# A change to a kernel

A Trainium2 kernel in raw Bass. Each change is traced through the code before it is run; then its result is given, and at the end why.

## The inputs

From the reference program:

~~~python
D_MODEL = 1024
BATCH = 1
SEQ = 512
DEPTH = 2
DEC_BATCH = 8
DEC_SEQ = 1
PAST_LEN = 256
PAGE_SIZE = 128
D_PLE = 256
N_AB_LAYERS = (DEPTH + 1) // 2
N_C_LAYERS = DEPTH // 2
H_A = 8
HD_A = 64
D_A = H_A * HD_A
D_B = D_MODEL - D_A
CONV_B = 3
D_RNN = D_MODEL
N_BLK_C = 8
BS_C = D_RNN // N_BLK_C
CONV_C = 4
LRU_C = 8.0
D_FF = 2816
Q_BLOCK = 128
N_NORMS = 7
EPS = 1e-6
NEG = -1e30
D_IN_AB = 3 * D_A + H_A + 3 * D_B
AB_SPLITS = (D_A, 2 * D_A, 3 * D_A, 3 * D_A + H_A, 3 * D_A + H_A + D_B, 3 * D_A + H_A + 2 * D_B)
kernel_name = 'fox_conv_rglru_hybrid_step'
~~~

The reference program's inputs, by name, type and shape:

~~~text
x_prompt: float32 [1, 512, 1024]
x_sample: float32 [8, 1, 1024]
p_prompt: float32 [2, 1, 512, 256]
p_sample: float32 [2, 8, 1, 256]
cache_k: float32 [20, 1, 128, 8, 64]
cache_v: float32 [20, 1, 128, 8, 64]
cache_logf: float32 [20, 1, 128, 8]
state_conv_b: float32 [8, 1, 2, 512]
state_conv_c: float32 [8, 1, 3, 1024]
state_h_c: float32 [8, 1, 1024]
page_table: int32 [8, 2]
norms: float32 [2, 7, 1024]
ffn1_wi: float32 [2, 1024, 5632]
ffn1_wo: float32 [2, 2816, 1024]
ffn2_wi: float32 [2, 1024, 5632]
ffn2_wo: float32 [2, 2816, 1024]
ple_w_pe: float32 [2, 256, 1024]
ple_w_pg: float32 [2, 1024, 1024]
ab_w_in: float32 [1, 1024, 3080]
ab_b_f: float32 [1, 8]
ab_conv_w: float32 [1, 3, 512]
ab_w_out: float32 [1, 1024, 1024]
c_w_in: float32 [1, 1024, 2048]
c_conv_w: float32 [1, 4, 1024]
c_conv_b: float32 [1, 1024]
c_w_rg: float32 [1, 8, 128, 128]
c_b_rg: float32 [1, 1024]
c_w_ig: float32 [1, 8, 128, 128]
c_b_ig: float32 [1, 1024]
c_lam: float32 [1, 1024]
c_w_out: float32 [1, 1024, 1024]
~~~

## The kernel

This version passes the check below. Parts that the changes do not touch are left out, as marked.

~~~python
import math
from contextlib import ExitStack
import numpy as np
import concourse.bass as bass
from concourse import mybir
F32 = mybir.dt.float32
F32R = mybir.dt.float32r
I32 = mybir.dt.int32
ALU = mybir.AluOpType
ACT = mybir.ActivationFunctionType
AXX = mybir.AxisListType.X
P = 128
D = 1024
KC = D // P
SEQ, DEC = 512, 8
TOK = SEQ + DEC
HALF = TOK // 2
DEPTH = 2
D_FF = 2816
FT = D_FF // P
HID = (12, FT - 12)
HEADS, HD = 8, 64
AC = HEADS * HD // P
D_A = HEADS * HD
CB, CC = 3, 4
LRU_C = 8.0
PLE_K = 256 // P
PAGES, PAGE = 2, 128
PAST = PAGES * PAGE
BH = DEC * HEADS
NN = 7
EPS = 1e-6
NEG = -1e30
QB = SEQ // P
ACCS = 4
UNIT = 2048
RING = 4
STEPS = DEC * PAGES // RING
PARAMS = {}
# ... lines 40 to 45 left out
N_PARAMS = _at
IDENT, MASK, SAME_B, TO_BH, TO_ROWS = 0, P, 2 * P, 2 * P + DEC, 2 * P + DEC + BH
N_CONST = TO_ROWS + AC * P
def decode_step(h):
    return ["dec_s2", "dec_s3", "dec_t", "dec_p", "dec_o0", "dec_o1", "dec_o2", "dec_o3"][h]
B_TILES = {4: [0, 1], 5: [2], 6: [3]}
MIX_HEAD = 7
class Plan:
    def __init__(self):
        self.job, self.units, self.unit, self.last_of, self.size = {}, [], {}, {}, 0
    def add_job(self, name, unit=None):
        self.job[name] = len(self.job)
        if unit is not None:
            self.last_of[unit] = name
    def add_unit(self, name, what):
        size = what[3] * sum(b - a for a, b in what[4])
        self.unit[name] = len(self.units)
        self.units.append((name, self.size, size, what))
        self.size += P * size
    def refills(self):
        return {job: self.unit[u] + 2 for u, job in self.last_of.items() if self.unit[u] + 2 < len(self.units)}
def col(i, n=1):
    return (i * P, (i + n) * P)
def make_plan():
    pl = Plan()
    def first_group(s, tiles, units):
        pl.add_job(f"{s}.pre")
        for n in range(3):
            pl.add_job(f"{s}.{tiles[n]}", units[n // 2])
        pl.add_job(f"{s}.{tiles[3]}", units[1])
    def out_tiles(s, what, k, ks, tag=""):
        for m in range(KC):
            pl.add_unit(f"{s}.out{tag}{m}", (*what, k, ks, [col(m)]))
            pl.add_job(f"{s}.out{tag}{m}", f"{s}.out{tag}{m}")
    def out_pairs(s, what):
        for m in range(0, KC, 2):
            pl.add_unit(f"{s}.out{m}", (*what, 0, KC, [col(m, 2)]))
            pl.add_job(f"{s}.out{m}", f"{s}.out{m}")
            pl.add_job(f"{s}.out{m + 1}", f"{s}.out{m}")
    def ffn(s, name, layer):
        if s % 4:
            pl.add_job(f"{s}.post")
        for half, k0 in enumerate((0, HID[0])):
            for j in range(k0, k0 + HID[half]):
                pl.add_unit(f"{s}.in{j}", (name + "_wi", layer, 0, KC, [col(j), col(FT + j)]))
            if half == 0:
                first_group(s, ["g0", "u0", "g1", "u1"], [f"{s}.in0", f"{s}.in1"])
            for j in range(k0 + 2 * (half == 0), k0 + HID[half]):
                pl.add_job(f"{s}.g{j}", f"{s}.in{j}")
                pl.add_job(f"{s}.u{j}", f"{s}.in{j}")
            out_tiles(s, (name + "_wo", layer), k0, HID[half], "ab"[half])
# ... lines 97 to 153 left out
        def pair(kind, m):
            pl.add_job(f"{s}.{kind}{m}", f"{s}.{kind}{m}")
            pl.add_job(f"{s}.{kind}{m + 1}", f"{s}.{kind}{m}")
        def gates(m):
            pl.add_unit(f"{s}.ri{m}", ("c_w_ri", 0, 0, 1, [col(2 * m, 4)]))
            for n in (m, m + 1):
                pl.add_job(f"{s}.r{n}", f"{s}.ri{m}")
                pl.add_job(f"{s}.i{n}", f"{s}.ri{m}")
        def gate(m):
            pl.add_unit(f"{s}.gt{m}", ("c_w_in", 0, 0, KC, [col(m, 2)]))
            pair("gt", m)
# ... lines 165 to 184 left out
PLAN = make_plan()
SUBS = 4 * DEPTH
POSTS = [s for s in range(SUBS) if s % 4]
IS_FFN = lambda s: s % 2 == 0
S_AB, S_C = 1, 5
def trunk(nc, weights, params_d, const_d, x_d, p_d, kpages_d, vpages_d, lfpages_d, table_d,
          y_o, k_o, v_o, logf_o, cx_o, cbstate_o, xr_o, ccstate_o, h_o):
    J, U = PLAN.job, PLAN.unit
    REFILL = PLAN.refills()
# ... lines 194 to 196 left out
    with ctx:
        def sb(name, shape, dt=F32):
            return ctx.enter_context(nc.sbuf_tensor(name, shape, dt))
        def sem(name):
            return ctx.enter_context(nc.semaphore(name))
        def overlay(*groups):
            made, most = [], 0
            for group in groups:
                with ExitStack() as own:
                    made += [own.enter_context(nc.sbuf_tensor(n, s, dt)) for n, s, dt in group]
                    most = max(most, sum(4 * math.prod(s[1:]) for _, s, _ in group))
            sb("under_" + groups[0][0][0], [P, (most + 63) // 4])
            return made
# ... lines 210 to 219 left out
        one = sb("one", [P, 1])
        eps = sb("eps", [P, 1])
        table_use = sb("table_use", [P, 1])
        rs_pre = sb("rs_pre", [P, TOK])
        rs_post = sb("rs_post", [P, TOK])
        xsum = sb("xsum", [P, TOK])
        ysum = sb("ysum", [P, TOK])
        xsq = [sb(f"xsq{i}", [P, TOK]) for i in range(2)]
        ysq = [sb(f"ysq{i}", [P, TOK]) for i in range(2)]
        t = [sb(f"t{i}", [P, TOK]) for i in range(2)]
        lru = sb("lru", [P, 4 * KC])
        xr_tail = sb("xr_tail", [P, KC, CC - 1 + DEC])
        y, ring, v_tok, xi = overlay(
            [("y", [P, KC, TOK], F32)],
            [("ring", [P, RING, D_A], F32), ("v_tok", [P, QB, D_A], F32)],
            [("xi", [P, KC, TOK], F32)])
        (hid_hi, hid_lo, gs0, gs1, us0, us1,
         p_raw, p_hi, p_lo, sig,
         q, k, v, conv, sc, pt, ckb, logf, ch, cq, nmx, den, rden, cx_tail,
         ch_hi, ch_lo, qbd, kqbd, sT, dlf, dch, ds, dsn, pT, onew, dnmx, dden, dtmp,
         lru_a, lru_v, gt, xc_hi, xc_lo) = overlay(
            [("hid_hi", [P, HID[0], TOK], F32R), ("hid_lo", [P, HID[0], TOK], F32R),
             ("gs0", [P, TOK], F32), ("gs1", [P, TOK], F32), ("us0", [P, TOK], F32), ("us1", [P, TOK], F32)],
            [("p_raw", [P, PLE_K, TOK], F32), ("p_hi", [P, PLE_K, TOK], F32R), ("p_lo", [P, PLE_K, TOK], F32R),
             ("sig", [P, KC, TOK], F32)],
            [("q", [P, AC, TOK], F32), ("k", [P, AC, TOK], F32), ("v", [P, AC, TOK], F32),
             ("conv", [P, AC, TOK], F32), ("sc", [P, QB, SEQ], F32), ("pt", [P, QB, SEQ], F32),
             ("ckb", [P, SEQ], F32), ("logf", [HEADS, TOK], F32), ("ch", [HEADS, SEQ], F32),
             ("cq", [P, QB, HEADS], F32), ("nmx", [P, QB], F32), ("den", [P, QB], F32), ("rden", [P, QB], F32),
             ("cx_tail", [P, AC, CB - 1 + DEC], F32),
             ("ch_hi", [HEADS, SEQ], F32R), ("ch_lo", [HEADS, SEQ], F32R), ("qbd", [P, DEC, AC, 2], F32), ("kqbd", [P, DEC, AC, 2], F32), ("sT", [P, PAGES * BH], F32),
             ("dlf", [BH, PAST + 1], F32), ("dch", [BH, PAST + 1], F32), ("ds", [BH, PAST + 1], F32),
             ("dsn", [BH, DEC], F32), ("pT", [P, PAGES * BH], F32), ("onew", [P, AC, DEC], F32),
             ("dnmx", [BH, 1], F32), ("dden", [BH, 1], F32), ("dtmp", [BH, DEC], F32)],
            [("lru_a", [P, KC, TOK], F32), ("lru_v", [P, KC, TOK], F32), ("gt", [P, KC, TOK], F32),
             ("xc_hi", [P, 4, TOK], F32R), ("xc_lo", [P, 4, TOK], F32R)])
        gs, us = [gs0, gs1], [us0, us1]
        ident_r = sb("ident_r", [HEADS, HEADS], F32R)
        table = sb("table", [1, DEC * PAGES], I32)
        ident = const[:, IDENT:IDENT + P]
        mask = const[:, MASK:MASK + P]
        same_b = const[0:BH, SAME_B:SAME_B + DEC]
        to_bh = const[0:HEADS, TO_BH:TO_BH + BH]
        to_rows = const[0:BH, TO_ROWS:TO_ROWS + AC * P]
        acc = [ctx.enter_context(nc.psum_tensor(f"acc{i}", [P, 2, 512], F32)) for i in range(ACCS)]
        def par(name, i=0, n=1, parts=P):
            at = PARAMS[name][0] + i
            return params[0:parts, at:at + n]
        def gain(s, which, c, scaled=False):
            src = half_norm if scaled else params
            at = ((s // 4) * NN + which) * KC + c
            return src[:, at:at + 1]
        def pre_gain(s, c):
            return gain(s, (0, 2, 4, 6)[s % 4], c)
        def post_gain(s, c):
            return gain(s, (None, 1, 3, 5)[s % 4], c, scaled=IS_FFN(s - 1))
        def mixed_of(c, early, late):
            return early[:, c, :] if c < 4 else late[:, c, :]
        def cols(ap, half):
            return ap[:, half * HALF:(half + 1) * HALF]
        def two(ap):
            return ap.rearrange("p (a n) -> p a n", a=2)
        def acc_of(name):
            return acc[J[name] % ACCS]
        def tile_of(j):
            return acc[j % ACCS][:, :, 0:HALF]
        in_x = [sem(f"in_x{c}") for c in range(KC)]
        in_params, in_const, in_table = sem("in_params"), sem("in_const"), sem("in_table")
        raw_loaded = [sem(f"raw_loaded{i}") for i in range(2)]
        quarter_loaded = [[sem(f"quarter_loaded{n}_{i}") for i in range(3)] + [raw_loaded[n]] for n in range(2)]
        quarter_hi, quarter_lo = sem("quarter_hi"), sem("quarter_lo")
        p_loaded = sem("p_loaded")
        ring_loaded = sem("ring_loaded")
        lf_loaded = sem("lf_loaded")
        hi_ready, lo_ready = sem("hi_ready"), sem("lo_ready")
        acc_ready = sem("acc_ready")
        drained = [sem(f"drained{i}") for i in range(ACCS)]
        consts_made = sem("consts_made")
        half_made, nl_act, nl_made = sem("half_made"), sem("nl_act"), sem("nl_made")
        table_set = sem("table_set")
        y7_half, post_half, root_half, rs_half = sem("y7_half"), sem("post_half"), sem("root_half"), sem("rs_half")
        ysq7_ready, across_lo = sem("ysq7_ready"), sem("across_lo")
        rs_ready = sem("rs_ready")
        ysq_ready, ysum_added = sem("ysq_ready"), sem("ysum_added")
        xsq_ready, xsum_added = sem("xsq_ready"), sem("xsum_added")
        t_ready, x_ready, ple_x = sem("t_ready"), sem("x_ready"), sem("ple_x")
        acth_ready, actl_ready = sem("acth_ready"), sem("actl_ready")
        silu_ready, h_ready = sem("silu_ready"), sem("h_ready")
        hidh_ready, hidl_ready = sem("hidh_ready"), sem("hidl_ready")
        ph_ready, pl_ready, sig_ready, pe_t = sem("ph_ready"), sem("pl_ready"), sem("sig_ready"), sem("pe_t")
        y_stored = sem("y_stored")
        stored = sem("stored")
        f_z, f_exp, f_log, f_ch = sem("f_z"), sem("f_exp"), sem("f_log"), sem("f_ch")
        ch_hi_ready, ch_lo_ready, ident_ready = sem("ch_hi_ready"), sem("ch_lo_ready"), sem("ident_ready")
        scores_ready, exp_ready, probs_ready = sem("scores_ready"), sem("exp_ready"), sem("probs_ready")
        cx_made, cx_ready, bcx_ready = sem("cx_made"), sem("cx_ready"), sem("bcx_ready")
        mixh_ready, mixl_ready = sem("mixh_ready"), sem("mixl_ready")
        qbd_zero, qbd_ready, kqbd_ready = sem("qbd_zero"), sem("qbd_ready"), sem("kqbd_ready")
        dscores_ready, dexp_ready, dprobs_ready = sem("dscores_ready"), sem("dexp_ready"), sem("dprobs_ready")
        xc_ready, xch_ready, xcl_ready = sem("xc_ready"), sem("xch_ready"), sem("xcl_ready")
        tail_ready = sem("tail_ready")
        tr_done, a_done, a2_ready, ti_ready = sem("tr_done"), sem("a_done"), sem("a2_ready"), sem("ti_ready")
        v_ready, xi_ready, root_ready, gelu_ready = sem("v_ready"), sem("xi_ready"), sem("root_ready"), sem("gelu_ready")
        u_ready = sem("u_ready")
        hs_ready, hg_ready = sem("hs_ready"), sem("hg_ready")
        dve_order, act_order = sem("dve_order"), sem("act_order")
        block = ctx.enter_context(nc.Block())
        def across(s):
            return REFILL[f"{s - 1}.out" + ("b" if IS_FFN(s - 1) else "") + str(KC - 1)]
        ACROSS = [across(s) for s in POSTS]
        def wait_job(eng, name_or_j):
            j = J[name_or_j] if isinstance(name_or_j, str) else name_or_j
            eng.wait_ge(acc_ready, j + 1)
        def wait_drained(eng, name):
            eng.wait_ge(drained[J[name] % ACCS], J[name] // ACCS + 1)
        def drains(ins, name):
            ins.then_inc(drained[J[name] % ACCS], 1)
        stat_order = [f"{s}.{w}" for s in range(SUBS) for w in ("post", "pre") if f"{s}.{w}" in J]
        def rs_count(name):
            return stat_order.index(name) + 1
        def x_count(s, c):
            return KC * POSTS.index(s) + c + 1
        def wait_x(eng, s, c):
            if s == 0:
                eng.wait_ge(in_x[c], 16)
            elif s % 4 == 0:
                eng.wait_ge(ple_x, KC * (s // 4 - 1) + c + 1)
            else:
                eng.wait_ge(x_ready, x_count(s, c))
# ... lines 349 to 359 left out
            def load(n, slot, size, src):
                sp.wait_ge(lo_ready, n - 1)
                sp.dma_start(raw[slot][:, 0:size], src.rearrange("(p n) -> p n", p=P)).then_inc(raw_loaded[slot], 16)
# ... lines 363 to 383 left out
        def _(pool):
# ... lines 385 to 389 left out
            def add_squares(s):
                for c in range(1, KC):
                    pool.wait_ge(xsq_ready, KC * s + c + 1)
                    if c > 1:
                        pool.wait_ge(xsum_added, (KC - 1) * s + c - 1)
                    nc.gpsimd.tensor_tensor(xsum[:, :], xsum[:, :], xsq[c % 2][:, :], ALU.add)\
                        .then_inc(xsum_added, 1)
            def store(out, src):
                pool.dma_start(out, src).then_inc(stored, 16)
                count[0] += 16
            count = [0]
            for s in range(SUBS):
# ... lines 402 to 425 left out
                    def gather(step):
                        src = kpages_d if step < STEPS else vpages_d
                        if step:
                            wait_job(pool, f"{s}.dec_{'so'[(step - 1) // STEPS]}{(step - 1) % STEPS}")
                        for i in range(RING):
                            n = step % STEPS * RING + i
                            page = pool.value_load(table[0:1, n:n + 1], min_val=0, max_val=kpages_d.shape[0] - 1)
                            pool.dma_start(ring[:, i, :], src[bass.ds(page, 1), :, :]
                                           .rearrange("a p n -> (a p) n")).then_inc(ring_loaded, 16)
# ... lines 435 to 465 left out
                if s == S_C:
# ... lines 467 to 475 left out
                    for c in range(KC):
                        pool.wait_ge(root_ready, c + 1)
                        pool.wait_ge(xi_ready, c + 1)
                        nc.gpsimd.tensor_tensor(lru_v[:, c, :], lru_v[:, c, :], xi[:, c, :], ALU.mult)\
                            .then_inc(u_ready, 1)
# ... lines 481 to 484 left out
        def _(act):
            order = [0]
            def chained(ins):
                order[0] += 1
                ins.then_inc(act_order, 1)
                act.wait_ge(act_order, order[0])
            def split_hi(n, slot, size, before=None):
                act.wait_ge(raw_loaded[slot], 16 * (n // 2) + 16 if isinstance(n, int) else n)
                if before is not None:
                    act.wait_ge(acc_ready, before + 1)
                nc.scalar.activation(w_hi[slot][:, 0:size], raw[slot][:, 0:size], ACT.Copy).then_inc(hi_ready, 1)
            def refill(n):
                split_hi(n, n % 2, PLAN.units[n][2], last_job[n - 2] if n >= 2 else None)
            def done(name):
                if name in REFILL and REFILL[name] not in ACROSS:
                    refill(REFILL[name])
            def split_quarter(n, i):
                part = slice(i * UNIT // 4, (i + 1) * UNIT // 4)
                act.wait_ge(quarter_loaded[n][i], 16)
                nc.scalar.activation(w_hi[n][:, part], raw[n][:, part], ACT.Copy)\
                    .then_inc(quarter_hi if i < 3 else hi_ready, 1)
# ... lines 506 to 509 left out
            def statistics(name, rs):
                wait_job(act, name)
                drains(nc.scalar.activation(two(rs[:, :]), tile_of(J[name]), ACT.Sqrt, bias=eps[:, 0:1]), name)
            def high(s, c):
                wait_x(act, s, c)
                if c == 0:
                    act.wait_ge(in_params, 16)
                nc.scalar.activation(act_hi[:, c, :], x[:, c, :], ACT.Copy, scale=pre_gain(s, c))\
                    .then_inc(acth_ready, 1)
                if c >= 3:
                    act.wait_ge(xsum_added, (KC - 1) * s + c - 2)
                nc.scalar.activation(xsum[:, :] if c == 0 else xsq[c % 2][:, :], x[:, c, :], ACT.Square)\
                    .then_inc(xsq_ready, 1)
            def begin(s):
                if s % 4:
                    a = acc_of(f"{s}.post")
                    act.wait_ge(post_half, POSTS.index(s) + 1)
                    nc.scalar.activation(cols(rs_post, 0), a[:, 0, 0:HALF], ACT.Sqrt, bias=eps[:, 0:1])\
                        .then_inc(root_half, 1)
                    wait_job(act, f"{s}.post")
                    drains(nc.scalar.activation(cols(rs_post, 1), a[:, 1, 0:HALF], ACT.Sqrt, bias=eps[:, 0:1]),
                           f"{s}.post")
                    refill(across(s))
# ... lines 533 to 542 left out
            def hidden(s, j, jobs, e, unit_hi):
                g, u, tile = jobs
                act.wait_ge(drained[g % ACCS if isinstance(g, int) else g[0]],
                            g // ACCS + 1 if isinstance(g, int) else g[1])
                nc.scalar.activation(gs[e][:, :], gs[e][:, :], ACT.Silu).then_inc(silu_ready, 1)
                unit_hi()
                act.wait_ge(h_ready, tile + 1)
                nc.scalar.activation(hid_hi[:, j, :] if isinstance(j, int) else
                                     hid_hi[:, j, :].rearrange("p a n -> p (a n)"),
                                     us[e][:, :], ACT.Copy).then_inc(hidh_ready, 1)
            def squares(s, m, e, name):
# ... lines 554 to 564 left out
                if m < KC - 1:
                    nc.scalar.activation(ysq[e][:, :] if m else ysum[:, :], y[:, m, :], ACT.Square)\
                        .then_inc(ysq_ready, 1)
                    return
                for half in range(2):
                    if half:
                        wait_drained(act, name)
                    else:
                        act.wait_ge(y7_half, n + 1)
                    nc.scalar.activation(cols(ysq[e], half), cols(y[:, m, :], half), ACT.Square)\
                        .then_inc(ysq7_ready, 1)
            def ffn(s):
# ... lines 577 to 581 left out
                    def straight(i):
                        for e in range(2):
                            j = k0 + 2 * i + e
                            if j == 0:
                                done(f"{s}.u0")
                            hidden(s, j - k0, (J[f"{s}.g{j}"], J[f"{s}.u{j}"], tile0 + j), e,
                                   lambda: done(f"{s}.u{j}") if j else None)
# ... lines 589 to 608 left out
            def hidden_refill(n, last, i):
                slot = n % 2
                act.wait_ge(raw_loaded[slot], 16 * i + 16 * ((n + 2) // 2 + 1))
                act.wait_ge(acc_ready, ACCS * i + (last + 1))
                nc.scalar.activation(w_hi[slot][:, :], raw[slot][:, :], ACT.Copy).then_inc(hi_ready, 1)
            def attention(s):
                for m in range(4):
                    done(f"{s}.q{m}")
                act.wait_ge(f_z, 1)
                chained(nc.scalar.activation(xsq[0][0:HEADS, :], t[0][0:HEADS, :], ACT.Abs))
                nc.scalar.activation(xsq[1][0:HEADS, :], xsq[0][0:HEADS, :], ACT.Exp, scale=-1.0).then_inc(f_exp, 1)
                done(f"{s}.f")
                act.wait_ge(in_const, 16)
# ... lines 622 to 633 left out
                def decay_row(h):
                    name = f"{s}.ck{h}"
                    wait_job(act, name)
                    if h:
                        wait_drained(act, f"{s}.s{h - 1}.2")
                    drains(nc.scalar.activation(ckb[:, :], acc_of(name)[:, 0, :], ACT.Copy), name)
                def exponentials(h):
                    for qb in range(QB):
                        w = (qb + 1) * P
                        act.wait_ge(scores_ready, QB * h + qb + 1)
                        nc.scalar.activation(sc[:, qb, 0:w], sc[:, qb, 0:w], ACT.Exp, bias=nmx[:, qb:qb + 1],
                                             accum_out=den[:, qb:qb + 1]).then_inc(exp_ready, 1)
                decay_row(0)
                exponentials(0)
                for h in range(HEADS):
                    if h == 2:
                        act.wait_ge(dscores_ready, 1)
                        nc.scalar.activation(ds[:, :], ds[:, :], ACT.Exp, bias=dnmx[:, 0:1],
                                             accum_out=dden[:, 0:1]).then_inc(dexp_ready, 1)
                    if h == MIX_HEAD:
                        wait_job(act, f"{s}.b{AC - 1}")
                        for c in range(AC):
                            act.wait_ge(bcx_ready, c + 1)
                            nc.scalar.activation(act_hi[:, AC + c, :], conv[:, c, :], ACT.Copy).then_inc(mixh_ready, 1)
                    for kb in (0, 2):
                        name = f"{s}.pt{h}.{kb}"
                        wait_job(act, name)
                        if h:
                            wait_job(act, f"{s}.pv{h - 1}")
                        a = acc_of(name)
                        chained(nc.scalar.activation(pt[:, kb, kb * P:SEQ], a[:, 0, kb * P:SEQ], ACT.Copy))
                        drains(nc.scalar.activation(pt[:, kb + 1, (kb + 1) * P:SEQ], a[:, 1, (kb + 1) * P:SEQ], ACT.Copy),
                               name)
                    if h + 1 < HEADS:
                        decay_row(h + 1)
                        exponentials(h + 1)
                    name = f"{s}.pv{h}"
                    wait_job(act, name)
                    r = HD * (h % 2)
                    drains(nc.scalar.activation(q[r:r + HD, h // 2, 0:SEQ], acc_of(name)[r:r + HD, 0, :], ACT.Copy), name)
                    for n in tiles_at(s, h):
                        done(n)
                for i in range(STEPS):
                    wait_drained(act, f"{s}.dec_o{i}")
                for c in range(AC):
                    wait_drained(act, f"{s}.pv{2 * c}")
                    wait_drained(act, f"{s}.pv{2 * c + 1}")
                    nc.scalar.activation(act_hi[:, c, :], q[:, c, :], ACT.Copy).then_inc(mixh_ready, 1)
                for m in range(KC):
                    squares(s, m, m % 2, f"{s}.out{m}")
                    done(f"{s}.out{m}")
            def recurrent(s):
                def conv_hi(c):
                    if c >= 4:
                        wait_job(act, f"{s}.i{c - 4}")
                    act.wait_ge(xc_ready, c + 1)
                    nc.scalar.activation(xc_hi[:, c % 4, :], xi[:, c, :], ACT.Copy).then_inc(xch_ready, 1)
                    nc.scalar.activation(xr_tail[:, c, :], lru_v[:, c, SEQ - CC + 1:TOK], ACT.Copy)\
                        .then_inc(tail_ready, 1)
                def gates(c):
                    tr, th, a2, ti = ysq[0], ysq[1], xsq[0], xsq[1]
                    name = f"{s}.r{c}"
                    wait_job(act, name)
                    if c:
                        act.wait_ge(tr_done, c)
                    drains(nc.scalar.activation(two(tr[:, :]), tile_of(J[name]), ACT.Tanh, scale=0.5,
                                                bias=lru[:, 2 * KC + c:2 * KC + c + 1]), name)
                    wait_drained(act, name)
                    name = f"{s}.i{c}"
                    wait_job(act, name)
                    if c:
                        act.wait_ge(xi_ready, c)
                    drains(nc.scalar.activation(two(ti[:, :]), tile_of(J[name]), ACT.Tanh, scale=0.5,
                                                bias=lru[:, 3 * KC + c:3 * KC + c + 1]), name)
                    nc.scalar.activation(lru_a[:, c, :], tr[:, :], ACT.Exp, scale=lru[:, c:c + 1],
                                         bias=lru[:, c:c + 1]).then_inc(a_done, 1)
                    if c:
                        act.wait_ge(v_ready, c)
                    nc.scalar.activation(th[:, :], tr[:, :], ACT.Tanh, scale=lru[:, KC + c:KC + c + 1],
                                         bias=lru[:, KC + c:KC + c + 1]).then_inc(tr_done, 1)
                    act.wait_ge(a_done, c + 1)
                    nc.scalar.activation(a2[:, :], lru_a[:, c, :], ACT.Square).then_inc(a2_ready, 1)
                act.wait_ge(nl_made, 1)
                for kind, c in c_steps("scalar"):
                    if kind == "conv":
                        conv_hi(c)
                    elif kind == "refill":
                        done(f"{s}.{c}")
                    elif kind == "gates":
                        gates(c)
                        done(f"{s}.i{c}")
                    elif kind == "gt":
                        done(f"{s}.gt{c}")
                for c in range(KC):
                    act.wait_ge(v_ready, c + 1)
                    nc.scalar.activation(lru_v[:, c, :], lru_v[:, c, :], ACT.Sqrt, scale=0.25).then_inc(root_ready, 1)
                def gelu(c):
                    wait_drained(act, f"{s}.gt{c}")
                    nc.scalar.activation(gt[:, c, :], gt[:, c, :], ACT.Gelu_apprx_tanh).then_inc(gelu_ready, 1)
                def mixed_hi(c):
                    act.wait_ge(hg_ready, c + 1)
                    nc.scalar.activation(mixed_of(c, xc_hi, act_hi), t[c % 2][:, :], ACT.Copy).then_inc(mixh_ready, 1)
                for c in range(4):
                    gelu(c)
                for c in range(4, KC):
                    done(f"{s}.gt{c}")
                    mixed_hi(c - 4)
                    gelu(c)
                wait_job(act, f"{s}.gt{KC - 1}")
                for c in range(4, KC):
                    mixed_hi(c)
                for m in range(KC):
                    squares(s, m, m % 2, f"{s}.out{m}")
                    done(f"{s}.out{m}")
            def ple(s):
                for m in range(KC):
                    wait_drained(act, f"{s}.gate{m}")
                    nc.scalar.activation(sig[:, m, :], sig[:, m, :], ACT.Sigmoid).then_inc(sig_ready, 1)
                    done(f"{s}.gate{m}")
                    if m == KC - 1 and s + 1 < SUBS:
                        wait_job(act, f"{s}.gate{m}")
                        high(s + 1, 0)
                    if m % 4 == 3:
                        done(f"{s}.pe{m}")
            for s in range(SUBS):
                begin(s)
                {S_AB: attention, S_C: recurrent}.get(s, ffn if IS_FFN(s) else ple)(s)
        @block.vector
        def _(dve):
            order = [0]
            def chained(ins):
                order[0] += 1
                ins.then_inc(dve_order, 1)
                dve.wait_ge(dve_order, order[0])
            def split_lo(slot, size, n):
                dve.wait_ge(hi_ready, n + 1)
                nc.vector.tensor_tensor(w_lo[slot][:, 0:size], raw[slot][:, 0:size],
                                        w_hi[slot][:, 0:size].bitcast(F32), ALU.subtract).then_inc(lo_ready, 1)
            def refill(n):
                split_lo(n % 2, PLAN.units[n][2], n)
            def done(name):
                if name in REFILL and REFILL[name] not in ACROSS:
                    refill(REFILL[name])
# ... lines 777 to 789 left out
            def split_quarter(n, i):
                part = slice(i * UNIT // 4, (i + 1) * UNIT // 4)
                if i < 3:
                    dve.wait_ge(quarter_hi, 2 * i + n + 1)
                else:
                    dve.wait_ge(hi_ready, n + 1)
                nc.vector.tensor_tensor(w_lo[n][:, part], raw[n][:, part], w_hi[n][:, part].bitcast(F32),
                                        ALU.subtract).then_inc(quarter_lo if i < 3 else lo_ready, 1)
# ... lines 798 to 811 left out
            def low(s, c):
                dve.wait_ge(acth_ready, KC * s + c + 1)
                nc.vector.scalar_tensor_tensor(out=act_lo[:, c, :], in0=x[:, c, :], scalar=pre_gain(s, c),
                                               in1=act_hi[:, c, :].bitcast(F32), op0=ALU.mult,
                                               op1=ALU.subtract).then_inc(actl_ready, 1)
            def begin(s):
                if s % 4:
                    name = f"{s}.post"
                    dve.wait_ge(root_half, POSTS.index(s) + 1)
                    nc.vector.reciprocal(cols(rs_post, 0), cols(rs_post, 0)).then_inc(rs_half, 1)
                    wait_drained(dve, name)
                    nc.vector.reciprocal(cols(rs_post, 1), cols(rs_post, 1)).then_inc(rs_ready, 1)
                    dve.wait_ge(rs_half, POSTS.index(s) + 1)
                    dve.wait_ge(half_made, 1)
                for c in range(1 if s and s % 4 == 0 else 0, KC):
                    if s == 0 and c % 2 == 0:
                        split_quarter(0, c // 2)
                    if s % 4:
                        dve.wait_ge(rs_ready, rs_count(f"{s}.post"))
                        nc.vector.scalar_tensor_tensor(out=t[c % 2][:, :], in0=y[:, c, :], scalar=post_gain(s, c),
                                                       in1=rs_post[:, :], op0=ALU.mult, op1=ALU.mult)\
                            .then_inc(t_ready, 1)
                        dve.wait_ge(t_ready, x_count(s, c))
# ... lines 835 to 846 left out
            def scaled(out, name):
                wait_job(dve, name)
                drains(nc.vector.tensor_tensor(two(out), tile_of(J[name]), two(rs_pre[:, :]), ALU.mult), name)
# ... lines 850 to 864 left out
            def last_output(s, name, add):
                m = KC - 1
                for half in range(2):
                    src, out = acc_of(name)[:, half, 0:HALF], cols(y[:, m, :], half)
                    ins = nc.vector.tensor_tensor(out, src, out, ALU.add) if add else nc.vector.tensor_copy(out, src)
                    if half:
                        drains(ins, name)
                    else:
                        ins.then_inc(y7_half, 1)
            def add_square(s, m):
                if m in (0, KC - 1):
                    return
                n = POSTS.index(s + 1)
                dve.wait_ge(ysq_ready, (KC - 1) * n + m + 1)
                if m > 1:
                    dve.wait_ge(ysum_added, (KC - 2) * n + m - 1)
                nc.vector.tensor_tensor(ysum[:, :], ysum[:, :], ysq[m % 2][:, :], ALU.add).then_inc(ysum_added, 1)
            def ffn(s):
                tile0 = FT * (s // 2)
# ... lines 884 to 886 left out
                    def straight(i):
                        for e in range(2):
                            j = k0 + 2 * i + e
                            g, u = J[f"{s}.g{j}"], J[f"{s}.u{j}"]
                            if j == 0:
                                done(f"{s}.u0")
                            hidden(j - k0, e, (g % ACCS, g + 1, g // ACCS + 1), (u % ACCS, u + 1, u // ACCS + 1),
                                   tile0 + j, lambda: done(f"{s}.u{j}") if j else None)
# ... lines 895 to 924 left out
            def mixer_out(s):
                for m in range(KC):
                    name = f"{s}.out{m}"
                    wait_job(dve, name)
                    if m < KC - 1:
                        drains(nc.vector.tensor_copy(two(y[:, m, :]), tile_of(J[name])), name)
                    else:
                        last_output(s, name, False)
                    add_square(s, m)
                    done(name)
            def attention(s):
# ... lines 936 to 941 left out
                def key_scores(i):
                    name = f"{s}.dec_s{i}"
                    wait_job(dve, name)
                    pick = lambda z: z.rearrange("p (g n) -> p g n", g=PAGES)[:, :, i * BH // STEPS:(i + 1) * BH // STEPS]
                    ins = nc.vector.tensor_copy(pick(sT[:, :]), pick(acc_of(name)[:, 0, 0:PAGES * BH]))
                    if i == STEPS - 1:
                        chained(ins)
                        ins = nc.vector.tensor_tensor(dtmp[:, :], acc_of(name)[0:BH, 1, 0:DEC], same_b, ALU.mult)
                    drains(ins, name)
                name = f"{s}.f"
                z, mag, e = t[0][0:HEADS, :], xsq[0][0:HEADS, :], xsq[1][0:HEADS, :]
                wait_job(dve, name)
                drains(nc.vector.tensor_tensor(two(z), acc_of(name)[0:HEADS, :, 0:HALF], two(rs_pre[0:HEADS, :]),
# ... lines 955 to 960 left out
                def first_keys():
                    for m in (0, 1):
                        scaled(k[:, m, :], f"{s}.k{m}")
                        done(f"{s}.k{m}")
# ... lines 965 to 1078 left out
                    if h >= 4:
                        i = h - 4
                        name = f"{s}.dec_o{i}"
                        wait_job(dve, name)
                        n = DEC // STEPS
                        a = acc_of(name)[:, 0, 0:n * AC * 2].rearrange("p (b c r) -> p c b r", b=n, c=AC)
                        for r in range(2):
                            rows = slice(HD * r, HD * (r + 1))
                            ins = nc.vector.tensor_tensor(q[rows, :, SEQ + n * i:SEQ + n * (i + 1)], a[rows, :, :, r],
                                                          onew[rows, :, n * i:n * (i + 1)], ALU.add)
                            if r == 0:
                                chained(ins)
                        drains(ins, name)
                softmax(0)
                for h in range(HEADS):
                    if h < AC:
                        scaled(t[0][:, :], f"{s}.c{h}")
                        scaled(t[1][:, :], f"{s}.x{h}")
                    for m in B_TILES.get(h, []):
                        if m >= 2:
                            dve.wait_ge(bcx_ready, m - 1)
                        scaled(t[m % 2][:, :], f"{s}.b{m}")
                    decode(h)
                    if h < AC:
                        short_conv(h)
                    if h == MIX_HEAD:
                        for c in range(AC):
                            dve.wait_ge(mixh_ready, c + 1)
                            nc.vector.tensor_tensor(act_lo[:, AC + c, :], conv[:, c, :],
                                                    act_hi[:, AC + c, :].bitcast(F32), ALU.subtract)\
                                .then_inc(mixl_ready, 1)
                    if h + 1 < HEADS:
                        softmax(h + 1)
                    for n in tiles_at(s, h):
                        done(n)
                for c in range(AC):
                    dve.wait_ge(mixh_ready, AC + c + 1)
                    nc.vector.tensor_tensor(act_lo[:, c, :], q[:, c, :], act_hi[:, c, :].bitcast(F32), ALU.subtract)\
                        .then_inc(mixl_ready, 1)
                mixer_out(s)
            def recurrent(s):
                def conv_gates(c):
                    w = lambda j: par("convc_w", j * KC + c)
                    st = lambda j: par("state_c", (c * (CC - 1) + j) * DEC, DEC)
                    u, out = lru_v[:, c, :], xi[:, c, :]
                    wait_drained(dve, f"{s}.xr{c}")
                    chained(nc.vector.tensor_scalar(out, u, w(CC - 1), par("convc_b", c), ALU.mult, ALU.add))
                    for j in range(CC - 1):
                        back = CC - 1 - j
                        chained(nc.vector.scalar_tensor_tensor(out=out[:, SEQ:TOK], in0=st(j), scalar=w(j),
                                                               in1=out[:, SEQ:TOK], op0=ALU.mult, op1=ALU.add))
                        ins = nc.vector.scalar_tensor_tensor(out=out[:, back:SEQ], in0=u[:, 0:SEQ - back],
                                                             scalar=w(j), in1=out[:, back:SEQ],
                                                             op0=ALU.mult, op1=ALU.add)
                        if j < CC - 2:
                            chained(ins)
                    ins.then_inc(xc_ready, 1)
                def gates(c):
                    th, a2, ti = ysq[1], xsq[0], xsq[1]
                    dve.wait_ge(a2_ready, c + 1)
                    dve.wait_ge(tr_done, c + 1)
                    nc.vector.scalar_tensor_tensor(out=lru_v[:, c, :], in0=a2[:, :], scalar=1.0, in1=th[:, :],
                                                   op0=ALU.add, op1=ALU.mult).then_inc(v_ready, 1)
                    wait_drained(dve, f"{s}.i{c}")
                    nc.vector.scalar_tensor_tensor(out=xi[:, c, :], in0=ti[:, :], scalar=1.0, in1=xi[:, c, :],
                                                   op0=ALU.add, op1=ALU.mult).then_inc(xi_ready, 1)
                for kind, c in c_steps("vector"):
                    if kind == "drain":
                        scaled(lru_v[:, c, :], f"{s}.xr{c}")
                    elif kind == "conv":
                        conv_gates(c)
                    elif kind == "refill":
                        done(f"{s}.{c}")
                    elif kind == "gates":
                        gates(c)
                        done(f"{s}.i{c}")
                    else:
                        scaled(gt[:, c, :], f"{s}.gt{c}")
                        done(f"{s}.gt{c}")
                def mixed_lo(c):
                    dve.wait_ge(hg_ready, c + 1)
                    dve.wait_ge(mixh_ready, KC + c + 1)
                    nc.vector.tensor_tensor(mixed_of(c, xc_lo, act_lo), t[c % 2][:, :],
                                            mixed_of(c, xc_hi, act_hi).bitcast(F32), ALU.subtract)\
                        .then_inc(mixl_ready, 1)
                h0 = par("h0", 0, KC * DEC).rearrange("p (c b) -> p c b", c=KC)
                dve.wait_ge(a_done, KC)
                chained(nc.vector.tensor_tensor(lru_a[:, :, SEQ:TOK], lru_a[:, :, SEQ:TOK], h0, ALU.mult))
                for c in range(KC):
                    dve.wait_ge(u_ready, c + 1)
                    nc.vector.tensor_tensor(xi[:, c, SEQ:TOK], lru_a[:, c, SEQ:TOK], lru_v[:, c, SEQ:TOK], ALU.add)\
                        .then_inc(hs_ready, 1)
                    nc.vector.tensor_tensor_scan(xi[:, c, 0:SEQ], lru_a[:, c, 0:SEQ], lru_v[:, c, 0:SEQ], 0.0,
                                                 ALU.mult, ALU.add).then_inc(hs_ready, 1)
                    dve.wait_ge(hs_ready, 2 * c + 2)
                    dve.wait_ge(gelu_ready, c + 1)
                    if c >= 2:
                        dve.wait_ge(mixl_ready, KC + c - 1)
                        dve.wait_ge(mixh_ready, KC + c - 1)
                    nc.vector.tensor_tensor(t[c % 2][:, :], gt[:, c, :], xi[:, c, :], ALU.mult).then_inc(hg_ready, 1)
                    if c:
                        mixed_lo(c - 1)
                    if c < 4:
                        scaled(gt[:, c + 4, :], f"{s}.gt{c + 4}")
                        done(f"{s}.gt{c + 4}")
                mixed_lo(KC - 1)
                dve.wait_ge(stored, 16 * 8)
                mixer_out(s)
            def ple(s):
                def embedding(m):
                    name = f"{s}.pe{m}"
                    wait_job(dve, name)
                    dve.wait_ge(sig_ready, KC * (s // 4) + m + 1)
                    drains(nc.vector.tensor_tensor(two(sig[:, m, :]), tile_of(J[name]), two(sig[:, m, :]), ALU.mult),
                           name)
                    if s + 1 == SUBS:
                        wait_drained(dve, name)
                        nc.vector.tensor_tensor(x[:, m, :], x[:, m, :], sig[:, m, :], ALU.add).then_inc(ple_x, 1)
# ... lines 1197 to 1212 left out
        def _(pe):
            def claim(j, turn=None):
                if turn is not None:
                    pe.wait_ge(drained[j % ACCS], turn)
                elif j >= ACCS:
                    pe.wait_ge(drained[j % ACCS], j // ACCS)
                return acc[j % ACCS]
            def chunk(a, slot, at, hi, lo, first, last, width=P):
                for n, (w, m) in enumerate(((w_hi, hi), (w_hi, lo), (w_lo, hi))):
                    for half in range(2):
                        ins = nc.tensor.matmul(a[0:width, half, 0:HALF], w[slot][:, at:at + width],
                                               m[:, half * HALF:(half + 1) * HALF],
                                               start=first and n == 0, stop=last and n == 2)
                return ins
            def parts(hi, lo):
                return lambda c: (hi[:, c, :], lo[:, c, :])
            act_in = parts(act_hi, act_lo)
            def tile(j, slot, ks, at, inp, turn=None, wait=None, width=P):
                a = claim(j, turn)
                for c in range(ks):
                    if wait is not None:
                        wait(c)
                    ins = chunk(a, slot, at(c), *inp(c), c == 0, c == ks - 1, width)
                ins.then_inc(acc_ready, 1)
            def wait_unit(n):
                pe.wait_ge(lo_ready, n + 1)
            def pair(s, names, unit, ks=KC, tiles=2, inp=None):
                n = U[f"{s}.{unit}"]
                wait_unit(n)
                for i, name in enumerate(names):
                    tile(J[f"{s}.{name}"], n % 2, ks, lambda c: (c * tiles + i) * P, inp or act_in)
            def k_outer(jobs, units, inp, wait_hi, wait_lo, chunks=range(KC), before_last=lambda: None):
                accs = [claim(j) for j in jobs]
                def product(n, c, w, part, start, stop):
                    unit = units[n // 2]
                    at = (2 * c + n % 2) * P
                    for half in range(2):
                        ins = nc.tensor.matmul(accs[n][:, half, 0:HALF], w[unit % 2][:, at:at + P],
                                               part[:, half * HALF:(half + 1) * HALF], start=start, stop=stop)
                    return ins
                def wait_split(c, n, quarter, ready):
                    unit = units[n // 2]
                    if n % 2 == 0:
                        if unit < 2 and c % 2 == 0 and c < 6:
                            pe.wait_ge(quarter, c + n // 2 + 1)
                        elif unit in ACROSS and ready is lo_ready:
                            if c == 0:
                                pe.wait_ge(across_lo, ACROSS.index(unit) + 1)
                            elif c == 4:
                                pe.wait_ge(lo_ready, unit + 1)
                        elif c == (6 if unit < 2 else chunks[0]):
                            pe.wait_ge(ready, unit + 1)
# ... lines 1265 to 1281 left out
            def begin(s, tiles, units):
                if s % 4:
# ... lines 1284 to 1288 left out
                    for half in range(2):
                        pe.wait_ge(ysq7_ready, 2 * n + half + 1)
                        nc.tensor.matmul(a[:, half, 0:HALF], mean_of[:, :], cols(ysq[1], half), start=False, stop=True)\
                            .then_inc(acc_ready if half else post_half, 1)
                un = [U[f"{s}.{u}"] for u in units]
                def pre():
                    pe.wait_ge(xsum_added, (KC - 1) * (s + 1))
                    a = claim(J[f"{s}.pre"])
                    for half in range(2):
                        ins = nc.tensor.matmul(a[:, half, 0:HALF], mean_of[:, :], cols(xsum, half),
                                               start=True, stop=True)
                    ins.then_inc(acc_ready, 1)
# ... lines 1301 to 1328 left out
            def mixer_out(s, n0, chunks=range(KC), inp=act_in):
                un = [U[f"{s}.out0"], U[f"{s}.out2"]]
                k_outer([J[f"{s}.out{m}"] for m in range(3)], un, inp,
                        lambda c: pe.wait_ge(mixh_ready, n0 + list(chunks).index(c) + 1),
                        lambda c: pe.wait_ge(mixl_ready, n0 + list(chunks).index(c) + 1), chunks)
                tile(J[f"{s}.out3"], un[1] % 2, KC, lambda c: (2 * c + 1) * P, inp)
                for m in (4, 6):
                    pair(s, [f"out{m}", f"out{m + 1}"], f"out{m}", inp=inp)
# ... lines 1337 to 1343 left out
                def key_scores(i):
                    a = claim(J[f"{s}.dec_s{i}"])
                    pe.wait_ge(ring_loaded, 16 * RING * (i + 1))
                    for r in range(RING):
                        b, g = divmod(i * RING + r, PAGES)
                        for c in range(AC):
                            at = g * BH + b * HEADS + 2 * c
                            ins = nc.tensor.matmul(a[:, 0, at:at + 2], ring[:, r, c * P:(c + 1) * P],
                                                   qbd[:, b, c, :], start=True, stop=True)
                    if i == STEPS - 1:
                        ins = nc.tensor.matmul(a[0:BH, 1, 0:DEC], to_bh, logf[:, SEQ:TOK], start=True, stop=True)
                    ins.then_inc(acc_ready, 1)
# ... lines 1356 to 1463 left out
                def gates(m):
                    n = U[f"{s}.ri{m}"]
                    wait_unit(n)
                    for c in (m, m + 1):
                        pe.wait_ge(xcl_ready, c + 1)
                        for i, kind in enumerate("ri"):
                            j = J[f"{s}.{kind}{c}"]
                            a = claim(j)
                            chunk(a, n % 2, (2 * (c - m) + i) * P, xc_hi[:, c % 4, :], xc_lo[:, c % 4, :], True, True)\
                                .then_inc(acc_ready, 1)
# ... lines 1474 to 1483 left out
            def ple(s):
                begin(s, ["gate0", "gate1", "gate2", "gate3"], ["gate0", "gate2"])
                for m in (0, 4):
                    if m:
                        pair(s, ["gate4", "gate5"], "gate4")
                        pair(s, ["gate6", "gate7"], "gate6")
                    pe.wait_ge(pl_ready, s // 4 + 1)
                    pair(s, [f"pe{n}" for n in range(m, m + 4)], f"pe{m}", ks=PLE_K, tiles=4, inp=parts(p_hi, p_lo))
# ... lines 1492 to 1494 left out
def tiles_at(s, h):
    if h < AC:
        return [f"{s}.c{h}", f"{s}.x{h}"]
    return [f"{s}.b{m}" for m in B_TILES.get(h, [])]
def c_steps(engine):
    vector = engine == "vector"
    steps = [("drain", 0), ("drain", 1), ("drain", 2), ("refill", "xr1"), ("conv", 0), ("drain", 3),
             ("refill", "xr3"), ("conv", 1), ("gt", 0)]
    steps += [("conv", 2), ("gt", 1), ("conv", 3), ("gates", 0), ("gates", 1)] if vector else \
        [("gt", 1), ("gates", 0), ("conv", 2), ("gates", 1), ("conv", 3)]
    for m in (4, 6):
        steps += [("drain", m), ("conv", m), ("drain", m + 1), ("refill", f"xr{m + 1}")] if vector else \
            [("refill", f"xr{m + 1}"), ("conv", m)]
        gates = [("gates", m - 2), ("gates", m - 1)]
        steps += [("conv", m + 1), *gates] if vector else [*gates, ("conv", m + 1)]
    return steps + [("gt", 2), ("gt", 3), ("gates", 6), ("gates", 7)]
def kernel(**inputs):
# ... lines 1512 to 1515 left out
    def feature_major(m):
        return m.T.reshape(m.shape[1] // P, P, m.shape[0]).transpose(1, 0, 2)
    def by_chunk(m):
        lead = m.shape[:-1]
        return np.moveaxis(m.reshape(*lead, m.shape[-1] // P, P), -1, 0)
# ... lines 1521 to 1542 left out
    const[0:HEADS, TO_BH:TO_BH + BH] = np.tile(np.eye(HEADS), (1, DEC))
    const[0:BH, TO_ROWS:TO_ROWS + AC * P] = np.tile(np.repeat(np.eye(HEADS), HD, axis=1), (DEC, 1))
# ... lines 1545 to 1558 left out
    for name, value in host.items():
        value = np.ascontiguousarray(value)
        arrays[f"in_{name}"] = value
        args.append(nc.dram_tensor(f"in_{name}", value.shape, mybir.dt.from_np(value.dtype), kind="ExternalInput").ap())
    for name, shape in outs.items():
        args.append(nc.dram_tensor(f"out_{name}", shape, F32, kind="ExternalOutput").ap())
# ... lines 1565 to 1567 left out
    def tokens_of(m):
        return m.transpose(2, 1, 0).reshape(m.shape[2], -1)
# ... lines 1570 to 1583 left out
~~~

## The check

Each version is built for the chip and then run in the instruction-level simulator with its race detector on. The run must end, and the outputs must be finite and agree with the reference within bounds. A version can fail by a data race, a semaphore race, a deadlock, NaN or inf, wrong values, a read of memory that it has not written, or a refusal by the build. The simulator fills memory that was never written with NaN and refuses most reads of bytes that still belong to an earlier tile.

## Change 1, to the kernel above

~~~diff
--- before.py
+++ after.py
@@ -275,6 +275,8 @@
             return gain(s, (None, 1, 3, 5)[s % 4], c, scaled=IS_FFN(s - 1))
         def mixed_of(c, early, late):
             return early[:, c, :] if c < 4 else late[:, c, :]
+        def gate_buffers(c):
+            return (ysq[1], xsq[1]) if c % 2 == 0 else (t[0], rs_post)
         def cols(ap, half):
             return ap[:, half * HALF:(half + 1) * HALF]
         def two(ap):
@@ -691,7 +693,8 @@
                     nc.scalar.activation(xr_tail[:, c, :], lru_v[:, c, SEQ - CC + 1:TOK], ACT.Copy)\
                         .then_inc(tail_ready, 1)
                 def gates(c):
-                    tr, th, a2, ti = ysq[0], ysq[1], xsq[0], xsq[1]
+                    tr, a2 = ysq[0], xsq[0]
+                    th, ti = gate_buffers(c)
                     name = f"{s}.r{c}"
                     wait_job(act, name)
                     if c:
@@ -701,14 +704,14 @@
                     wait_drained(act, name)
                     name = f"{s}.i{c}"
                     wait_job(act, name)
-                    if c:
-                        act.wait_ge(xi_ready, c)
+                    if c >= 2:
+                        act.wait_ge(xi_ready, c - 1)
                     drains(nc.scalar.activation(two(ti[:, :]), tile_of(J[name]), ACT.Tanh, scale=0.5,
                                                 bias=lru[:, 3 * KC + c:3 * KC + c + 1]), name)
                     nc.scalar.activation(lru_a[:, c, :], tr[:, :], ACT.Exp, scale=lru[:, c:c + 1],
                                          bias=lru[:, c:c + 1]).then_inc(a_done, 1)
-                    if c:
-                        act.wait_ge(v_ready, c)
+                    if c >= 2:
+                        act.wait_ge(v_ready, c - 1)
                     nc.scalar.activation(th[:, :], tr[:, :], ACT.Tanh, scale=lru[:, KC + c:KC + c + 1],
                                          bias=lru[:, KC + c:KC + c + 1]).then_inc(tr_done, 1)
                     act.wait_ge(a_done, c + 1)
@@ -1134,7 +1137,8 @@
                             chained(ins)
                     ins.then_inc(xc_ready, 1)
                 def gates(c):
-                    th, a2, ti = ysq[1], xsq[0], xsq[1]
+                    a2 = xsq[0]
+                    th, ti = gate_buffers(c)
                     dve.wait_ge(a2_ready, c + 1)
                     dve.wait_ge(tr_done, c + 1)
                     nc.vector.scalar_tensor_tensor(out=lru_v[:, c, :], in0=a2[:, :], scalar=1.0, in1=th[:, :],
~~~

### Trace

1. The diff, hunk by hunk.
   - Hunk 1 adds `gate_buffers(c)`: even c gives `(ysq[1], xsq[1])`, odd c gives `(t[0], rs_post)`. All are SBUF [P, TOK] F32.
   - Hunk 2 (scalar `gates`): `tr, a2 = ysq[0], xsq[0]` stay single, and `th, ti` come from the pair.
   - Hunk 3 (scalar): `if c: act.wait_ge(xi_ready, c)` becomes `if c >= 2: act.wait_ge(xi_ready, c - 1)`. Likewise `v_ready, c` becomes `v_ready, c - 1` for c >= 2.
   - Hunk 4 (vector `gates`): `a2 = xsq[0]`, with `th, ti` from the same helper.

2. Names and shapes. `ysq`, `xsq`, `t` and `rs_post` are created with `sb(...)` outside any overlay, each [P, 520] F32. `two(ti[:, :])` splits 520 into 2 x 260, matching `tile_of`'s [P, 2, 260]. The ScalarE writes are whole fp32 SBUF tiles. VectorE reads th with xsq[0], and ti with xi, all from partition 0. No space is added, so operands and memory are in order.

3. Is `t[0]` still in use when gates(1) writes it as th? Its earlier use in sub-block 5 is the DVE product for even c in `begin`, consumed by the x update. ScalarE's `high(5, c)` calls `wait_x`, which for s=5 waits `x_ready` at x_count(5, c). The updates of x consume the t values, with part of that code left out. By c=7 ScalarE has passed x_ready at KC * POSTS.index(5) + 8, which follows the last t value. The printed waits give that order.

4. Is `rs_post` free when ti(1) lands in it? Its last reader before the gates is the DVE `scalar_tensor_tensor` for c=7, which increments `t_ready` and must precede x_ready for c=7. The same `high` wait covers it. Its next writer is `begin(6)`, on ScalarE, after the whole of `recurrent`. There the post job depends on the output products, which come after the gates. No live statistic is overwritten by the printed code.

5. Reuse of the pair at distance two.
   - c=2 writes ti = xsq[1] after `xi_ready >= 1`, which is DVE's completed xi(0), the reader of ti(0). th = ysq[1] follows `v_ready >= 1`, the reader of th(0).
   - c=3 writes rs_post after xi_ready >= 2 and t[0] after v_ready >= 2, which are the readers of c=1.
   - c=7 waits for 6 on both, the readers of c=5.
   
   The off-by-one is right for th and ti.

6. Later use of `t[0]`: DVE writes `t[c % 2]` at c=0 of the scan loop. It first waits `u_ready >= 1`. The pool increments that after `root_ready >= 1`, and ScalarE's first root follows `v_ready >= 1` only. The last odd reader of t[0] is DVE gates(7), increment v_ready=8. Before the scan loop, `dve.wait_ge(a_done, KC)` gives ScalarE's exp(7), not the read. However, `c_steps` ends ScalarE's gates(7) before the roots and ends DVE's gates(7) before the scan. The t[0] write is later on the same strict-FIFO vector queue, several instructions after gates(7)'s read. The write also follows a chained multiply on DVE. The `dve_order` wait behind that multiply, issued after gates(7), covers that read, so the t[0] write follows it.

7. Now `a2`, still the single `xsq[0]`. Its writer is ScalarE's `nc.scalar.activation(a2[:, :], lru_a[:, c, :], ACT.Square).then_inc(a2_ready, 1)`. Its reader is DVE's `in0=a2[:, :]` with `.then_inc(v_ready, 1)`. What keeps Square(c) behind DVE's read for c-1? Before the change `act.wait_ge(v_ready, c)` stood ahead of the th write and so ahead of Square(c). That wait guarded a2 as well as th. Now it demands only c-1, and nothing at c=1.

8. Trip c=1, all waits on ScalarE between Square(0) and Square(1).
   - The scalar order is gates 0, conv 2, gates 1.
   - conv_hi(2) waits `xc_ready >= 3`. On DVE conv 2 comes before gates 0, so this says nothing of the a2(0) read.
   - gates(1) waits job r1, `tr_done >= 1` (ScalarE's own), `wait_drained` of r1 (own drain), job i1, and `a_done >= 2` (own).
   - The new conditions skip both DVE waits because c < 2.
   - `done("5.i0")` does nothing: unit ri0's last job is i1.

9. Could the jobs r1 and i1 carry the order through PE? PE's gates wait `wait_unit`, `xcl_ready >= 2`, and the `drained` count of each bank. DVE's vector order is conv 2, gt 1, conv 3, gates 0, gates 1, with no drain and no conversion between gates 0 and gates 1. DVE gates(1) itself waits `a2_ready >= 2`, which is Square(1). Any DVE signal ordering Square(1) after the a2(0) read must therefore be v_ready or xi_ready from gates(0). The printed pool wait on xi_ready stands in the final loop behind root_ready, later than all gates. The producer of xcl_ready is in left-out lines, but its value 2 is for chunk 1, whose conversion precedes DVE's gates 0. No printed line gives the order.

10. Do other trips repeat it? At c=2, scalar conv 4 waits `xc_ready >= 5`. DVE's conv 4 comes after its gates 1, so that trip is ordered by accident. At c=3, scalar gates 2 and 3 are adjacent. v_ready >= 2 covers only reads up to a2(1), so Square(3) can overwrite a2(2). At c=7 the adjacent gates 6 and 7 give v_ready >= 6, covering up to a2(5), while a2(6) may be under read. Odd trips are exposed.

11. Does `a2_ready` misbehave as a semaphore? Only ScalarE increments it, in order, and DVE waits for c+1 as a lower bound. The relaxed counts remain monotone with single producers. Every new wait is weaker than the old one, so no cycle arises.

12. Weighing. th and ti are double-buffered soundly, while a2 lost its only guard. First met is Square(1) writing `xsq[0]` against DVE's read of `xsq[0]` for chunk 0, two engines with no semaphore between. This is unordered on every schedule, and a detector that goes by ordering should report it even if the timing happens to spare the values. Wrong values are possible but come after. The forecast is a data race.

Verdict before the run: it fails with a data race (chance of passing: 4 in 100).

### Result

The version failed with a data race.

~~~text
RaceCondition: Single-core race (core 0)
WRITE(xsq0) without proper synchronization with prior op READ(xsq0) which is DVE instruction #928, but this WRITE is only synchronized with DVE instructions through #919.
Prior Instruction I-5249 : DVE TensorScalarPtr wait:S[tr_done]>=1 out=[dt.float32@lru_v_set:[[4160, 128], [1, 520]]] in=[dt.float32@xsq0_set:[[520, 128], [1, 520]], 1, dt.float32@ysq1_set:[[520, 128], [1, 520]]] op0=AluOpType.add reverse0=False op1=AluOpType.mult reverse1=False apply_transpose=False is_tensor_scalar_addr=False is_scalar_tensor_tensor=True is_tensor_tensor_scan=False negate_second_output=False  update:S[v_ready]++1
Current Instruction I-2827 : ACT Activation wait:S[a_done]>=2 out=[dt.float32@xsq0_set:[[520, 128], [1, 520]]] in=[dt.float32@lru_a_set+520:[[4160, 128], [1, 520]], 0, 1, 0] func=ActivationFunctionType.Square  update:S[a2_ready]++1
~~~

## Trying a fix

Step 7 found this fault, and step 8 placed it: the WRITE is Square(1) in ACT I-2827, after `a_done` 2, and the READ is chunk 0 in DVE #928. ACT reaches only #919. The repair must give `xsq0` its own `v_ready` wait.

~~~diff
--- before.py
+++ after.py
@@ -716,4 +716,6 @@
                                          bias=lru[:, KC + c:KC + c + 1]).then_inc(tr_done, 1)
                     act.wait_ge(a_done, c + 1)
+                    if c:
+                        act.wait_ge(v_ready, c)
                     nc.scalar.activation(a2[:, :], lru_a[:, c, :], ACT.Square).then_inc(a2_ready, 1)
                 act.wait_ge(nl_made, 1)
~~~

Square(c) now follows the DVE read for c-1 on every trip, while `th` and `ti` keep both buffers and their distance-two waits. No cycle arises: DVE gates(c-1) needs only `a2_ready` and `tr_done` at c and the drain of i(c-1), all issued earlier by ACT. No space is added. The remaining risk is a use of `t[0]` or `rs_post` in left-out lines, which the first race could have hidden; the printed waits make that unlikely. Chance of passing: 90 in 100.

The patched version passed the check.

The pass confirms that `if c: act.wait_ge(v_ready, c)` before Square ends the reported race; on a chip the patched version was not run. It cures the fault and keeps `th` and `ti` paired. It gives up overlap between Square(c) and DVE's read for c-1; at c=2 and c=4 `xc_ready` already gave that order. In the cause, "must give `xsq0` its own `v_ready` wait" is too strong: a second `a2` buffer would also do.

## Why change 1 failed

The rule, from the code and the message: a wait lagging two trips protects a buffer with two copies, not one. Before the change, both `act.wait_ge(xi_ready, c)` and `act.wait_ge(v_ready, c)` stood ahead of Square(c).

The Trainium skill's architecture page says engines run in parallel and synchronize only through semaphores. A chip could therefore feed chunk 0 with chunk 1's squares; this was not run.

The trace in hindsight. The forecast was right. Steps 7 to 9 decided it: Square(1) against DVE's read for chunk 0.

Step 12 is false in "a2 lost its only guard". The old `act.wait_ge(xi_ready, c)` also stood before Square(c), and DVE increments `xi_ready` after the `a2` read in its in-order queue, so two waits were relaxed. At c=2 an order remained through `xc_ready` >= 5, as step 10 found. The word "only" in step 6's "follows `v_ready >= 1` only" is false too: ScalarE's gates(7) stands ahead of the first root and has already waited for `v_ready` >= 6. Step 6's conclusion rests on DVE's `dve_order` wait behind the chained multiply and stands.

The failing run settles step 9's doubt about the left-out lines: they did not order the pair. The later trips of step 10 were not run to a verdict in the failing version, and c=6 was not traced. Steps 3 and 4 leaned partly on left-out x-update lines; the patched version passed with `t[0]` and `rs_post` in use.

To carry over. When a cross-engine wait is relaxed from the previous trip to the one before it, list every buffer written after that wait, not just those newly paired, and check that each has two copies or another wait ordering its last reader.
